# A change to a kernel

A Trainium2 kernel in Tile. Each change is traced through the code before it is run; then its result is given, and at the end why.

## The inputs

From the reference program:

~~~python
D_MODEL = 1024
BATCH = 1
SEQ = 256
DEPTH = 2
SGU_CHUNK = 128
SGU_GROUPS = 4
SGU_WIDTH = 512
SGU_GROUP_W = SGU_WIDTH // SGU_GROUPS
SSM_WIDTH = 512
SSM_GROUP = 16
SSM_GROUPS = SSM_WIDTH // SSM_GROUP
SSM_STATE = 64
DT_MIN = 0.001
DT_MAX = 0.1
ATT_HEADS = 8
HEAD_DIM = 64
ATT_WIDTH = ATT_HEADS * HEAD_DIM
MOBA_BLOCK = 256
MOBA_TOPK = 3
Q_CHUNK = 128
N_BRANCH = 3
IN_COLS = 2 * SGU_WIDTH + SSM_WIDTH + 3 * ATT_WIDTH + N_BRANCH * D_MODEL
D_FF = -(-8 * D_MODEL // (3 * 256)) * 256
DN_ALPHA = (2 * DEPTH) ** 0.25
DN_BETA = (8 * DEPTH) ** -0.25
LN_EPS = 1e-5
NEG_INF = -1e30
kernel_name = "gated_hybrid_gmlp_s5_moba_deepnorm"
~~~

The reference program's inputs, by name, type and shape:

~~~text
x: float32 [1, 256, 1024]
w_in: float32 [2, 1024, 6144]
sgu_ln_g: float32 [2, 512]
sgu_ln_b: float32 [2, 512]
sgu_w: float32 [2, 4, 128, 128]
sgu_b: float32 [2, 4, 128]
ssm_lambda_re: float32 [2, 32, 64]
ssm_lambda_im: float32 [2, 32, 64]
ssm_log_dt: float32 [2, 32]
ssm_b_re: float32 [2, 32, 64, 16]
ssm_b_im: float32 [2, 32, 64, 16]
ssm_c_re: float32 [2, 32, 16, 64]
ssm_c_im: float32 [2, 32, 16, 64]
ssm_d: float32 [2, 512]
glu_w: float32 [2, 512, 512]
glu_b: float32 [2, 512]
w_branch_a: float32 [2, 512, 1024]
w_branch_b: float32 [2, 512, 1024]
w_branch_c: float32 [2, 512, 1024]
w_out: float32 [2, 1024, 1024]
ln1_g: float32 [2, 1024]
ln1_b: float32 [2, 1024]
ffn_w1: float32 [2, 1024, 2816]
ffn_w3: float32 [2, 1024, 2816]
ffn_w2: float32 [2, 2816, 1024]
ln2_g: float32 [2, 1024]
ln2_b: float32 [2, 1024]
~~~

## The kernel

This version passes the check below. Parts that the changes do not touch are left out, as marked.

~~~python
import math
from collections import deque
from contextlib import ExitStack
import concourse.bass as bass
import concourse.tile as tile
from concourse import mybir
from concourse._compat import with_exitstack
from concourse.masks import make_identity
F32 = mybir.dt.float32
F32R = mybir.dt.float32r
I32 = mybir.dt.int32
AF = mybir.ActivationFunctionType
OP = mybir.AluOpType
AX = mybir.AxisListType
P = 128
D = 1024
S = 256
DEPTH = 2
KD = D // P
FFT = 22
ALPHA = (2 * DEPTH) ** 0.25
EPS = 1e-5
GC = 0.044715
GS = math.sqrt(2.0 / math.pi)
# ... lines 25 to 40 stand in the diff
    plan += [("in_as", 3072 + D + 512 * c, q) for c in range(2) for q in range(4)]
    plan += [("glu", m, 0) for m in range(2)]
# ... lines 43 to 59 stand in the diff
class Weights:
    def __init__(self, nc, pool, wts):
        self.nc, self.pool, self.wts = nc, pool, wts
        self.n = DEPTH * NPC
        self.raw, self.split = {}, {}
        self.nr = self.ns = self.at = 0
    def _raw(self, upto):
        while self.nr < min(upto, self.n):
            t = self.pool.tile([P, 1024], F32, tag="raw", name=f"raw{self.nr}", bufs=RAW)
            self.nc.sync.dma_start(t, self.wts[self.nr])
            self.raw[self.nr] = t
            self.nr += 1
    def _split(self, upto):
        nc = self.nc
        while self.ns < min(upto, self.n):
            i = self.ns
            self._raw(i + 1)
            t = self.raw.pop(i)
# ... lines 78 to 84 stand in the diff
            self._raw(i + 1 + LOOK_RAW)
    def get(self, what):
        assert PLAN[self.at % NPC][0] == what, (PLAN[self.at % NPC], what)
        self._split(self.at + 1 + LOOK_SP)
        r = self.split.pop(self.at)
        self.at += 1
        return r
@with_exitstack
def tile_hybrid_trunk(ctx: ExitStack, tc: tile.TileContext, x, xt, wts, prm, sbc, sgw, sgb, lng, sgl, out):
    nc = tc.nc
    V, A, G, T_ = nc.vector, nc.scalar, nc.gpsimd, nc.tensor
# ... lines 96 to 109 stand in the diff
    prs = cp.tile([P, 56 * DEPTH], F32, name="prs")
    nc.sync.dma_start(prs, prm)
    xtmp = [wp.tile([P, 1024], F32, tag="raw", name=f"xt{i}", bufs=RAW) for i in range(2)]
    for t in range(2):
        nc.sync.dma_start(xtmp[t], xt[t])
    W._raw(2)
    ident = cp.tile([P, P], F32, name="ident")
    make_identity(nc, ident)
    dist = cp.tile([P, 384], F32, name="dist")
    G.iota(dist[:, 0:128], pattern=[[-1, 128]], base=0, channel_multiplier=1, allow_small_or_imprecise_dtypes=True)
    G.iota(dist[:, 128:384], pattern=[[-1, 256]], base=128, channel_multiplier=1, allow_small_or_imprecise_dtypes=True)
    G.affine_select(dist[:, 0:128], dist[:, 0:128], pattern=[[-1, 128]], compare_op=OP.is_ge, fill=BIG,
                    base=0, channel_multiplier=1)
    G.affine_select(dist[:, 128:384], dist[:, 128:384], pattern=[[-1, 256]], compare_op=OP.is_ge, fill=BIG,
                    base=128, channel_multiplier=1)
    mhalf = cp.tile([P, 1], F32, name="mhalf")
    G.memset(mhalf, -0.5)
    def split_x(src, t, k0):
        hi = xT[:, 0, k0:k0 + 4, t * P:(t + 1) * P]
        A.activation(hi, src, AF.Copy)
        V.tensor_tensor(xT[:, 1, k0:k0 + 4, t * P:(t + 1) * P], src, hi.bitcast(F32), OP.subtract)
# ... lines 131 to 133 left out
    W._split(2)
    for t in range(2):
        nc.sync.dma_start(xres[t], x[t])
    NS = DEPTH * 16
    par = {n: cp.tile([P, NS], F32, name="par_" + n) for n in ("r", "c", "s", "cr", "ci")}
    d_half = cp.tile([P, 4 * DEPTH], F32, name="d_half")
    gb_half = cp.tile([P, 4 * DEPTH], F32, name="gb_half")
    def ssm_params():
# ... lines 142 to 144 left out
        scr = work("gq", name="scr", bufs=3)
# ... lines 146 to 152 left out
        ta, tb, tcc, td, te, dt, th, em, two, sn = (free.pop() for _ in range(10))
        ti = free.pop().bitcast(I32)
        magic = 12582912.0
        def horner(o, z, cs):
            ts(o, z, cs[0], OP.mult)
            for c in cs[1:]:
                stt(o, o, c, z, OP.add, OP.mult)
        def exp_parts(z):
            ts(ta, z, 89.0, OP.min, -104.0, OP.max)
            ts(tb, ta, 1.0 / math.log(2.0), OP.mult, magic, OP.add)
            ts(tb, tb, magic, OP.subtract)
            stt(ta, tb, -0.693359375, ta, OP.mult, OP.add)
            stt(ta, tb, 2.12194440e-4, ta, OP.mult, OP.add)
            horner(em, ta, [1.0 / math.factorial(k) for k in range(8, 0, -1)])
            ts(tb, tb, 128.0, OP.min, -127.0, OP.max)
            ts(ti, tb, 127.0, OP.add, 8388608.0, OP.mult)
            return ti.bitcast(F32)
        two = exp_parts(ldt)
        stt(dt, em, 1.0, two, OP.add, OP.mult)
# ... lines 172 to 174 left out
        stt(par["r"], em, 1.0, two, OP.add, OP.mult)
        tt(em, em, two, OP.mult)
        stt(em, two, 1.0, em, OP.subtract, OP.add)
        ts(ta, th, 0.5, OP.mult)
        ts(tb, ta, 1.0 / math.pi, OP.mult, magic, OP.add)
        ts(tb, tb, magic, OP.subtract)
        for c in (3.140625, 9.67502593994140625e-4, 1.509957990978376432e-7):
            stt(ta, tb, -c, ta, OP.mult, OP.add)
# ... lines 183 to 185 left out
        stt(sn, sn, 1.0, ta, OP.add, OP.mult)
        horner(td, tb, [(-1) ** k / f(2 * k) for k in range(8, 0, -1)])
        stt(td, td, 1.0, sn, OP.add, OP.mult)
        ts(par["s"], td, 2.0, OP.mult)
        stt(sn, sn, -2.0, sn, OP.mult, OP.mult)
        ts(par["c"], sn, 1.0, OP.add)
        tt(em, em, par["c"], OP.mult)
        tt(em, em, sn, OP.add)
# ... lines 194 to 196 left out
        tt(ta, ta, tb, OP.add)
        V.reciprocal(te, ta)
        tt(ta, em, lre, OP.mult)
        tt(tb, td, lim, OP.mult)
        tt(ta, ta, tb, OP.add)
        tt(par["cr"], ta, te, OP.mult)
        tt(ta, td, lre, OP.mult)
        tt(tb, em, lim, OP.mult)
        tt(ta, ta, tb, OP.subtract)
        tt(par["ci"], ta, te, OP.mult)
    ssm_params()
    cpad = cp.tile([P, 2, 16, 32], F32, name="cpad")
    G.memset(cpad, 0.0)
    def mm(o, l, r, start, stop):
        T_.matmul(o, l, r, start=start, stop=stop, skip_group_check=True)
    def mm3(o, wh, wl, ah, al, start, stop, w_moves):
        prods = ((wh, ah), (wh, al), (wl, ah))
# ... lines 214 to 225 stand in the diff
            h, l = pcs[q]
            for kk in range(2):
                k = 2 * q + kk
                mm3(outs[t], h[:, 512 * kk:512 * kk + 512], l[:, 512 * kk:512 * kk + 512],
                    lhs(0, k, t), lhs(1, k, t), k == 0, k == ktiles - 1, True)
        if order == "kt":
            for q in range(npc):
# ... lines 233 to 244 stand in the diff
        return xT[:, part, k, t * P:(t + 1) * P]
    def w_stationary(what, o):
        h, l = W.get(what)
        for k in range(KD):
            mm3(o, h[:, P * k:P * k + P], l[:, P * k:P * k + P], xT[:, 0, k, :], xT[:, 1, k, :],
                k == 0, k == KD - 1, False)
        tick()
    def gelu2(o, src, half=False):
        shp = list(src.shape)
        sqv = work("gq", name="gq", bufs=3)[:, :math.prod(shp[1:])]
        if len(shp) == 3:
            sqv = sqv.rearrange("p (a b) -> p a b", a=shp[1])
        A.activation(sqv, src, AF.Square, scale=math.sqrt(GC * (4 if half else 1)))
# ... lines 258 to 280 stand in the diff
            V.scalar_tensor_tensor(y[:, c], y[:, c], rs, gb[1][:, c], OP.mult, OP.add)
            if last:
# ... lines 283 to 289 stand in the diff
    def bcast(dst, src, n):
        nc.sync.dma_start(dst, bass.AP(tensor=src.tensor, offset=src.offset, ap=[[0, P], [1, n]]))
    def br_tiles(name):
        return [sp.tile([P, 4, S], F32R, tag="br" + s, name=name + s, bufs=2) for s in "hl"]
    def ssm_prep(l):
        bst = work("tg", name="bst", bufs=4).rearrange("p (c i h) -> p c i h", c=2, i=16)
        nc.sync.dma_start(bst.rearrange("p c i h -> p (c i h)"), sbc[l, 0])
        cst = work("tg", name="cst", bufs=4).rearrange("p (c i h) -> p c i h", c=2, i=16)
        nc.sync.dma_start(cst.rearrange("p c i h -> p (c i h)"), sbc[l, 1])
        bb = sp.tile([P, 2, 16, 32], F32, tag="kT", name="bb")
        G.memset(bb, 0.0)
        bq = work("gq", (P, 2, 16, 16), name="bq", bufs=3)
        lc = slice(16 * l, 16 * l + 16)
        bc = {n: par[n][:, lc].unsqueeze(2).to_broadcast([P, 16, 16]) for n in ("cr", "ci")}
        for c in range(2):
            G.tensor_tensor(bq[:, 0], bst[:, 0], bc["cr" if c == 0 else "ci"], OP.mult)
            G.tensor_tensor(bq[:, 1], bst[:, 1], bc["ci" if c == 0 else "cr"], OP.mult)
            for q in range(2):
                pr = slice(64 * q, 64 * q + 64)
                G.tensor_tensor(bb[pr, c, :, 16 * q:16 * q + 16], bq[pr, 0], bq[pr, 1],
                                OP.subtract if c == 0 else OP.add)
        tab = sp.tile([P, 16, 2, P], F32, tag="tab", name="tab")
# ... lines 312 to 314 left out
        while m < P:
            w = min(16, 256 // m)
            for i in range(0, 16, w):
                ii = slice(i, i + w)
                cm = tab[:, ii, 0:1, m - 1:m].to_broadcast([P, w, 2, m])
                sm = tab[:, ii, 1:2, m - 1:m].to_broadcast([P, w, 2, m])
                n = tab[:, ii, :, m:2 * m]
                u = sp.tile([P, 512], F32, tag="tabt", name="tabt", bufs=1)[:, :w * 2 * m]
                u = u.rearrange("p (i c t) -> p i c t", i=w, c=2)
                E = V if l == 0 and (i // w) % 2 == 0 else G
                E.tensor_tensor(u, tab[:, ii, :, 0:m], sm, OP.mult)
                E.tensor_tensor(n, tab[:, ii, :, 0:m], cm, OP.mult)
                E.tensor_tensor(n[:, :, 0], n[:, :, 0], u[:, :, 1], OP.subtract)
                E.tensor_tensor(n[:, :, 1], n[:, :, 1], u[:, :, 0], OP.add)
            m *= 2
        for c in range(2):
            for q in range(2):
                G.tensor_scalar(cpad[64 * q:64 * q + 64, c, :, 16 * q:16 * q + 16], cst[64 * q:64 * q + 64, c],
                                0.5 if c == 0 else -0.5, None, OP.mult)
# ... lines 334 to 340 stand in the diff
                V.tensor_tensor(bt[1][:, c], b, bt[0][:, c].bitcast(F32), OP.subtract)
# ... lines 342 to 348 stand in the diff
        bcast(sg_g, sgl[l, 0], 512)
        bcast(sg_b, sgl[l, 1], 512)
        wtr = sp.tile([P, 4, P], F32, tag="wtr", name="wtr")
        nc.sync.dma_start(wtr, sgw[l])
        G.affine_select(wtr, wtr, pattern=[[0, 4], [1, P]], compare_op=OP.is_ge, fill=0.0,
# ... lines 354 to 380 stand in the diff
            cs = [tab[:, i, c, :].unsqueeze(1).unsqueeze(1).to_broadcast([P, 2, 2, P]) for c in range(2)]
            a1 = work("sa", (P, 2, 2, P))
            a2 = work("sb", (P, 2, 2, P))
            v = work("sv", (P, 2, 2, P))
            b = b.rearrange("p c (h s) -> p c h s", h=2)
            V.tensor_tensor(a1, b, cs[0], OP.mult)
            V.tensor_tensor(a2, b, cs[1], OP.mult)
            G.tensor_tensor(v[:, 0], a1[:, 0], a2[:, 1], OP.add)
            G.tensor_tensor(v[:, 1], a1[:, 1], a2[:, 0], OP.subtract)
            ss[i] = (cs, v)
        def ssm_scan(i):
            cs, v = ss[i]
            g = work("sg", (P, 2, 2, P), bufs=1)
            rb = par["r"][:, 16 * l + i:16 * l + i + 1].to_broadcast([P, P])
            for c in range(2):
                V.tensor_tensor_scan(g[:, c, 0], rb, v[:, c, 0], 0.0, OP.mult, OP.add)
            ini = sp.tile([P, 2, 2], F32, tag="ini", name="ini", bufs=2)
            e = g[:, :, 0, P - 1]
            V.tensor_scalar(ini[:, 0], e, tab[:, i, 1, P - 1:P], None, OP.mult)
            V.scalar_tensor_tensor(ini[:, 1, 0:1], e[:, 0:1], tab[:, i, 0, P - 1:P], ini[:, 0, 1:2], OP.mult, OP.subtract)
            V.scalar_tensor_tensor(ini[:, 1, 1:2], e[:, 1:2], tab[:, i, 0, P - 1:P], ini[:, 0, 0:1], OP.mult, OP.add)
            for c in range(2):
                V.tensor_tensor_scan(g[:, c, 1], rb, v[:, c, 1], ini[:, 1, c:c + 1], OP.mult, OP.add)
            a1 = work("sa", (P, 2, 2, P))
            a2 = work("sb", (P, 2, 2, P))
            h = work("sv", (P, 2, 2, P))
            V.tensor_tensor(a1, g, cs[0], OP.mult)
            V.tensor_tensor(a2, g, cs[1], OP.mult)
            G.tensor_tensor(h[:, 0], a1[:, 0], a2[:, 1], OP.subtract)
            G.tensor_tensor(h[:, 1], a1[:, 1], a2[:, 0], OP.add)
            ss[i] = h
        ys = {}
        def ssm_y(i):
# ... lines 414 to 420 stand in the diff
                          tile_position=(0, 32 * r))
            if r == 3:
                xh = work("gx", (P, S), bufs=1)
                dd = d_half[:, 4 * l + j:4 * l + j + 1]
# ... lines 425 to 446 stand in the diff
        brc = br_tiles("brc")
        at, atp = {}, {}
# ... lines 449 to 455 stand in the diff
            V.scalar_tensor_tensor(sc, dist, -(2.0 ** -(h + 1)), b[:, 0:384], OP.mult, OP.add)
            st = sp.tile([P, 3, 2], F32, tag="ast", name="ast", bufs=2)
            seg = [sc[:, 0:128], sc[:, 128:384]]
            for i in range(2):
                V.tensor_reduce(st[:, 0, i:i + 1], seg[i], AX.X, OP.max, negate=True)
            for i in range(2):
                A.activation(seg[i], seg[i], AF.Exp, bias=st[:, 0, i:i + 1], accum_out=st[:, 1, i:i + 1])
            V.reciprocal(st[:, 2], st[:, 1])
            for i in range(2):
                G.tensor_scalar(seg[i], seg[i], st[:, 2, i:i + 1], None, OP.mult)
            at[h] = sc
# ... lines 467 to 479 stand in the diff
            T_.matmul(po[:, 0:256], vt[0][:, hc], pt[:, 0:256], start=True, stop=False, skip_group_check=True,
                      tile_position=tp)
            T_.matmul(po[:, 128:256], vt[1][:, hc], pt[:, 256:384], start=False, stop=True, skip_group_check=True,
                      tile_position=tp)
# ... lines 484 to 538 stand in the diff
                A.activation(g, pg[t], AF.Tanh, scale=0.5)
                tg.append(g)
            return tg
        def merge(t, c, tg, ps, first):
            cc = slice(512 * c, 512 * c + 512)
            if first:
                V.scalar_tensor_tensor(merged[t][:, cc], tg, 1.0, ps, OP.add, OP.mult)
            else:
                V.scalar_tensor_tensor(tg, tg, 1.0, ps, OP.add, OP.mult)
# ... lines 548 to 571 stand in the diff
                    mm3(b[:, m, :], h_[:, c0:c0 + P], l_[:, c0:c0 + P], zt[0][:, k, :], zt[1][:, k, :],
                        k == 0, k == 3, False)
            t = work("gq", (P, 2, S), name="gl", bufs=3)
            for m in range(2):
                mi = 2 * m2 + m
                A.activation(t[:, m], b[:, m], AF.Tanh, scale=0.5, bias=gb_half[:, 4 * l + mi:4 * l + mi + 1])
            mc = slice(2 * m2, 2 * m2 + 2)
# ... lines 579 to 621 stand in the diff
        for i in range(2):
            bcast(gb2[i], lng[l, 1, i], D)
        def swi(o, p1, p3):
            t = work("sa", name="swt")
            V_in = t.rearrange("p (a b) -> p a b", a=p1.shape[1]) if len(p1.shape) == 3 else t
# ... lines 627 to 639 stand in the diff
            hh = work("sb", name="hh")
# ... lines 641 to 668 stand in the diff
            if i % 2 == 0:
                hc = br_tiles("hc")
            hh = work("sb", (P, 2, S), name="hh2")
            swi(hh, pp[0], pp[1])
            s = slice(2 * (i % 2), 2 * (i % 2) + 2)
            A.activation(hc[0][:, s, :], hh, AF.Copy, scale=0.5)
# ... lines 675 to 695 stand in the diff
    a = {k: np.asarray(v) for k, v in inp.items()}
    f = np.float32
    r = {}
    x = a["x"][0]
    r["x"] = np.ascontiguousarray(x.reshape(2, P, D))
    r["xt"] = np.ascontiguousarray(x.reshape(2, P, KD, P).transpose(0, 3, 2, 1).reshape(2, P, D))
    wts = np.empty((DEPTH * NPC, P, 1024), f)
    n = 0
    def act_st(w, c, q):
        return w[256 * q:256 * q + 256, c:c + 512].reshape(2, P, 512).transpose(1, 0, 2).reshape(P, 1024)
    def w_st(w, c):
        return w[:, c:c + P].reshape(-1, P, P).transpose(1, 0, 2).reshape(P, -1)
    for l in range(DEPTH):
        for what, c, q in PLAN:
            if what == "in_as":
                v = act_st(a["w_in"][l], c, q)
            elif what == "in_ws":
                v = w_st(a["w_in"][l], c)
            elif what in ("bra", "brb", "brc"):
                v = act_st(a["w_branch_" + what[2]][l], c, q)
            elif what == "glu":
                v = np.concatenate([w_st(a["glu_w"][l], P * (2 * c + m)) for m in range(2)], 1)
            elif what == "out":
                v = act_st(a["w_out"][l], c, q)
            elif what in ("w1as", "w3as"):
                v = act_st(a["ffn_" + what[:2]][l], c, q)
            elif what in ("w1", "w3"):
                v = w_st(a["ffn_" + what][l], P * c)
# ... lines 724 to 728 left out
    def states(z):
        return z.reshape(DEPTH, 16, P).transpose(2, 0, 1).reshape(P, DEPTH * 16)
    def chans(z):
        return z.reshape(DEPTH, 4, P).transpose(2, 0, 1).reshape(P, DEPTH * 4)
# ... lines 733 to 735 left out
    b = np.stack([a["ssm_b_re"], a["ssm_b_im"]], 1).reshape(DEPTH, 2, 16, P, 16).transpose(0, 3, 1, 2, 4)
    c = np.stack([a["ssm_c_re"], a["ssm_c_im"]], 1).reshape(DEPTH, 2, 16, 2, 16, 64)
    c = c.transpose(0, 3, 5, 1, 2, 4).reshape(DEPTH, P, 2, 16, 16)
    r["sbc"] = np.ascontiguousarray(np.stack([b, c], 1).reshape(DEPTH, 2, P, 512))
    r["sgw"] = np.ascontiguousarray(a["sgu_w"].transpose(0, 3, 1, 2))
    r["sgb"] = np.ascontiguousarray(a["sgu_b"].reshape(DEPTH, 512))
# ... lines 742 to 745 left out
def kernel(**inputs):
# ... lines 747 to 753 left out
    for name in _ARGS:
        v = data[name]
        arrays[f"in_{name}_dram"] = v
        args.append(nc.dram_tensor(f"in_{name}_dram", v.shape, _mybir.dt.from_np(v.dtype), kind="ExternalInput").ap())
    args.append(nc.dram_tensor("out_0_dram", (S, D), _mybir.dt.float32, kind="ExternalOutput").ap())
# ... lines 759 to 761 left out
    return r.results[0]["out_0_dram"].reshape(1, S, D)
~~~

## The check

Each version is built for the chip and then run in the instruction-level simulator with its race detector on. The run must end, and the outputs must be finite and agree with the reference within bounds. A version can fail by a data race, a semaphore race, a deadlock, NaN or inf, wrong values, a read of memory that it has not written, or a refusal by the build. The simulator fills memory that was never written with NaN and refuses most reads of bytes that still belong to an earlier tile. Tile gives a tile its slot at its first write; tiles of one tag take their slots in the order in which the code first writes them, while other ready work may be reordered; a deadlock over slots is found when the kernel is built.

## Change 1, to the kernel above

~~~diff
--- before.py
+++ after.py
@@ -25,16 +25,23 @@
 BIG = 2.56e32
 RAW, NSP = 4, 6
 LOOK_RAW, LOOK_SP = 4, 2
-POOL_LO = 0
+SSM_AT, SSM_STEP = 8, 2.7
+ATT_AT, ATT_STEP, ATT_LAG = 24, 1.7, 1.5
+ON_POOL = (2, 3, 72, 73)
+MANUAL = True
+W2_STEP = (3, 2, 2, 2, 2, 2, 2, 2, 1)
+def on_pool(i):
+    i %= NPC
+    return i in ON_POOL or 8 <= i < 56 and i % 3 == 2
 def piece_plan():
     plan = []
     plan += [("in_as", 2560, q) for q in range(4)]
     plan += [("in_ws", 1024 + P * m, 0) for m in range(4)]
+    plan += [("in_as", 512, q) for q in range(4)]
+    plan += [("in_ws", P * m, 0) for m in range(4)]
     plan += [("in_ws", 2048 + P * m, 0) for m in range(4)]
     plan += [("in_ws", 1536 + P * m, 0) for m in range(4)]
-    plan += [("in_as", 512, q) for q in range(4)]
-    plan += [("in_ws", P * m, 0) for m in range(4)]
-    for b in (2, 0):
+    for b in (0, 2):
         for c in range(2):
             plan += [("in_as", 3072 + b * D + 512 * c, q) for q in range(4)]
             plan += [("br" + "abc"[b], 512 * c, q) for q in range(2)]
@@ -43,17 +50,13 @@
     plan += [("brb", 512 * c, q) for c in range(2) for q in range(2)]
     plan += [("out", 512 * c, q) for c in range(2) for q in range(4)]
     plan += [("w1as", 0, q) for q in range(4)] + [("w3as", 0, q) for q in range(4)]
-    w2next = 0
+    done = 0
     for i in range(9):
         m = 4 + 2 * i
         plan += [("w1", m, 0), ("w1", m + 1, 0), ("w3", m, 0), ("w3", m + 1, 0)]
-        if i == 0:
-            plan += [("w2", kk, 0) for kk in range(4)]
-            w2next = 4
-        else:
-            plan += [("w2", kk, 0) for kk in range(w2next, w2next + 2)]
-            w2next += 2
-    plan += [("w2", kk, 0) for kk in range(w2next, FFT)]
+        plan += [("w2", kk, 0) for kk in range(done, done + W2_STEP[i])]
+        done += W2_STEP[i]
+    plan += [("w2", kk, 0) for kk in range(done, FFT)]
     return plan
 PLAN = piece_plan()
 NPC = len(PLAN)
@@ -78,7 +81,7 @@
             hi = self.pool.tile([P, 1024], F32R, tag="whi", name=f"whi{i}", bufs=NSP)
             lo = self.pool.tile([P, 1024], F32R, tag="wlo", name=f"wlo{i}", bufs=NSP)
             nc.scalar.activation(hi, t, AF.Copy)
-            eng = nc.gpsimd if POOL_LO and i % POOL_LO == POOL_LO - 1 else nc.vector
+            eng = nc.gpsimd if on_pool(i) else nc.vector
             eng.tensor_tensor(lo, t, hi.bitcast(F32), OP.subtract)
             self.split[i] = (hi, lo)
             self.ns += 1
@@ -96,14 +99,18 @@
     cp = ctx.enter_context(tc.tile_pool(name="cp", bufs=1))
     wp = ctx.enter_context(tc.tile_pool(name="wp", bufs=1))
     sp = ctx.enter_context(tc.tile_pool(name="sp", bufs=1))
-    ps_acc = ctx.enter_context(tc.tile_pool(name="psacc", bufs=4, space=bass.MemoryType.PSUM))
-    ps_mm = ctx.enter_context(tc.tile_pool(name="psmm", bufs=4, space=bass.MemoryType.PSUM))
+    psum = ctx.enter_context(tc.tile_pool(name="pp", bufs=1, space=bass.MemoryType.PSUM))
     def work(tag, shape=(P, 512), name=None, bufs=2):
         return sp.tile(list(shape), F32, tag=tag, name=name or tag, bufs=bufs)
-    def acc(name):
-        return ps_acc.tile([P, 512], F32, tag="acc", name=name)
-    def mmb(name):
-        return ps_mm.tile([P, 512], F32, tag="mm", name=name)
+    if MANUAL:
+        ctx.enter_context(tc.manual_schedule())
+    turn = {}
+    def bank(group, name):
+        n = turn.get(group, 0)
+        turn[group] = n + 1
+        return psum.tile([P, 512], F32, tag=f"b{group[n % len(group)]}", name=name)
+    AS, WS, SD, PY, ACC = (0, 1, 2), (3, 4), (5, 6), (7,), (0, 1, 2, 7)
+    FF, XT, PV = (3, 4, 5, 6), (5, 6), (4,)
     W = Weights(nc, wp, wts)
     xT = cp.tile([P, 2, KD, S], F32R, name="xT")
     xres = [cp.tile([P, D], F32, name=f"xres{t}") for t in range(2)]
@@ -214,12 +221,15 @@
         for n, (w, a) in enumerate(prods):
             l, r = (a, w) if w_moves else (w, a)
             mm(o, l, r, start and n == 0, stop and n == 2)
-    side = deque()
-    def tick(n=1):
-        for _ in range(n):
-            if side:
-                side.popleft()()
-    def act_stationary(what, lhs, ktiles, outs, order="kt", ticks=1):
+    side = []
+    def at_piece(n, f):
+        side.append((n, len(side), f))
+        side.sort(key=lambda e: e[:2])
+    def tick():
+        n = W.at % NPC or NPC
+        while side and side[0][0] <= n:
+            side.pop(0)[2]()
+    def act_stationary(what, lhs, ktiles, outs, order="kt", mid=None):
         npc = ktiles // 2
         pcs = []
         def go(q, t):
@@ -233,12 +243,14 @@
                 pcs.append(W.get(what))
                 go(q, 0)
                 go(q, 1)
-                tick(ticks)
+                tick()
         else:
             for q in range(npc):
                 pcs.append(W.get(what))
                 go(q, 0)
-                tick(ticks)
+                tick()
+            if mid:
+                mid()
             for q in range(npc):
                 go(q, 1)
     def x_lhs(part, k, t):
@@ -258,23 +270,24 @@
         V.scalar_tensor_tensor(sqv, sqv, 1.0, src, OP.add, OP.mult)
         A.activation(sqv, sqv, AF.Tanh, scale=GS * (2 if half else 1))
         V.scalar_tensor_tensor(o, sqv, 1.0, src, OP.add, OP.mult)
-    def rstd_of(y, n, eps, name):
-        st = sp.tile([P, 2, 6], F32, tag="bst", name="bst", bufs=2)
-        for i in range(n // 512):
-            V.bn_stats(st[:, i, :], y[:, 512 * i:512 * i + 512])
+    def rstd_of(st, eps):
         mv = sp.tile([P, 2], F32, tag="mv", name="mv", bufs=2)
-        V.bn_aggr(mv, st[:, :n // 512, :])
+        V.bn_aggr(mv, st)
         ve = sp.tile([P, 1], F32, tag="ve", name="ve", bufs=2)
         G.tensor_scalar(ve, mv[:, 1:2], eps, None, OP.add)
         rs = sp.tile([P, 1], F32, tag="rs", name="rs", bufs=2)
         G.tensor_tensor(rs, ve, mhalf, OP.pow)
         return mv[:, 0:1], rs
-    def layer_norm(t, pss, gb, last):
+    lns = {}
+    def ln_half(t, h, ps):
+        c = slice(512 * h, 512 * h + 512)
+        if h == 0:
+            lns[t] = sp.tile([P, 2, 6], F32, tag="bst", name="bst", bufs=2)
+        V.scalar_tensor_tensor(xres[t][:, c], xres[t][:, c], ALPHA, ps, OP.mult, OP.add)
+        V.bn_stats(lns[t][:, h, :], xres[t][:, c])
+    def ln_fin(t, gb, last):
         y = xres[t]
-        for h in range(2):
-            c = slice(512 * h, 512 * h + 512)
-            V.scalar_tensor_tensor(y[:, c], y[:, c], ALPHA, pss[h], OP.mult, OP.add)
-        mu, rs = rstd_of(y, D, EPS, "ln")
+        mu, rs = rstd_of(lns.pop(t), EPS)
         for h in range(2):
             c = slice(512 * h, 512 * h + 512)
             V.scalar_tensor_tensor(y[:, c], y[:, c], mu, gb[0][:, c], OP.subtract, OP.mult)
@@ -283,7 +296,7 @@
                 nc.sync.dma_start(out[t * P:(t + 1) * P, c], y[:, c])
     def x_transpose(t):
         for h in range(2):
-            b = mmb("xtp").rearrange("p (k s) -> p k s", k=4)
+            b = bank(XT, "xtp").rearrange("p (k s) -> p k s", k=4)
             for k in range(4):
                 T_.transpose(b[:, k, :], xres[t][:, 512 * h + P * k:512 * h + P * k + P], ident)
             split_x(b, t, 4 * h)
@@ -334,7 +347,7 @@
         def b_transpose():
             bt = [cp.tile([P, 2, 4, P], F32R, tag="bt" + s, name="bt" + s) for s in "hl"]
             for c in range(2):
-                b = mmb("btp").rearrange("p (j s) -> p j s", j=4)
+                b = bank(WS, "btp").rearrange("p (j s) -> p j s", j=4)
                 for j in range(4):
                     T_.transpose(b[:, j, :], bb[:, c, 4 * j:4 * j + 4, :].rearrange("p i h -> p (i h)"), ident)
                 A.activation(bt[0][:, c], b, AF.Copy)
@@ -342,7 +355,9 @@
             return bt
         return b_transpose, tab
     prep = ssm_prep(0)
+    late = None
     for l in range(DEPTH):
+        turn.clear()
         b_transpose, tab = prep
         sg_g = work("tg", name="sg_g", bufs=4)
         sg_b = work("tg", name="sg_b", bufs=4)
@@ -354,27 +369,27 @@
                         base=0, channel_multiplier=-1)
         sgbt = sp.tile([P, 4, P], F32, tag="sgbt", name="sgbt")
         bcast(sgbt.rearrange("p g t -> p (g t)"), sgb[l], 512)
-        pv = [acc(f"pv{t}") for t in range(2)]
-        act_stationary("in_as", x_lhs, KD, pv, order="tk")
+        pv = [bank(AS, f"pv{t}") for t in range(2)]
+        act_stationary("in_as", x_lhs, KD, pv, order="tk", mid=late)
         vt = [sp.tile([P, 512], F32, tag=f"vt{t}", name=f"vt{t}") for t in range(2)]
         for t in range(2):
             A.activation(vt[t], pv[t], AF.Copy)
         uT = [sp.tile([P, 4, S], F32R, tag="uT" + s, name="uT" + s) for s in "hl"]
         for m2 in range(2):
-            b = mmb("pu").rearrange("p (m s) -> p m s", m=2)
+            b = bank(WS, "pu").rearrange("p (m s) -> p m s", m=2)
             for m in range(2):
                 w_stationary("in_ws", b[:, m, :])
             uh = uT[0][:, 2 * m2:2 * m2 + 2, :]
             A.activation(uh, b, AF.Copy)
             V.tensor_tensor(uT[1][:, 2 * m2:2 * m2 + 2, :], b, uh.bitcast(F32), OP.subtract)
         bt = b_transpose()
-        zt = br_tiles("z")
+        zt = []
         zf = sp.tile([P, 4, S], F32, tag="zf", name="zf")
         ss = {}
         def ssm_bu(i):
             j, r = divmod(i, 4)
             rr = slice(32 * r, 32 * r + 32)
-            b = mmb("pbu").rearrange("p (c s) -> p c s", c=2)
+            b = bank(SD, "pbu").rearrange("p (c s) -> p c s", c=2)
             for c in range(2):
                 mm3(b[:, c, :], bt[0][rr, c, j, :], bt[1][rr, c, j, :], uT[0][rr, j, :], uT[1][rr, j, :],
                     True, True, False)
@@ -414,7 +429,7 @@
             j, r = divmod(i, 4)
             h = ss.pop(i)
             if r == 0:
-                ys[j] = mmb("py")
+                ys[j] = bank(PY, "py")
             o = ys[j][32 * r:32 * r + 32, 0:S]
             for c in range(2):
                 T_.matmul(o, cpad[:, c, i, :], h[:, c].rearrange("p h s -> p (h s)"), start=c == 0, stop=c == 1, skip_group_check=True,
@@ -425,22 +440,53 @@
                 V.scalar_tensor_tensor(xh, uT[0][:, j, :].bitcast(F32), dd, ys[j][:, 0:S], OP.mult, OP.add)
                 V.scalar_tensor_tensor(xh, uT[1][:, j, :].bitcast(F32), dd, xh, OP.mult, OP.add)
                 gelu2(zf[:, j, :], xh, half=True)
-                A.activation(zt[0][:, j, :], zf[:, j, :], AF.Copy)
-                V.tensor_tensor(zt[1][:, j, :], zf[:, j, :], zt[0][:, j, :].bitcast(F32), OP.subtract)
-        for i in range(19):
-            if i < 16:
-                side.append(lambda i=i: ssm_bu(i))
-            def rest(i=i):
-                if 1 <= i <= 16:
-                    ssm_scan(i - 1)
-                if i >= 3:
-                    ssm_y(i - 3)
-            side.append(rest)
+        def z_split(j):
+            if not zt:
+                zt.extend(br_tiles("z"))
+            A.activation(zt[0][:, j, :], zf[:, j, :], AF.Copy)
+            V.tensor_tensor(zt[1][:, j, :], zf[:, j, :], zt[0][:, j, :].bitcast(F32), OP.subtract)
+        for i in range(16):
+            at_piece(SSM_AT + SSM_STEP * i, lambda i=i: ssm_bu(i))
+            at_piece(SSM_AT + SSM_STEP * (i + 0.5), lambda i=i: ssm_scan(i))
+            at_piece(SSM_AT + SSM_STEP * (i + 1.2), lambda i=i: ssm_y(i))
+        for j in range(4):
+            at_piece(max(37 + j, SSM_AT + SSM_STEP * (4 * j + 4.2)), lambda j=j: z_split(j))
+        psv = [bank(AS, f"psv{t}") for t in range(2)]
+        act_stationary("in_as", x_lhs, KD, psv)
+        vv = sp.tile([P, 2, 512], F32, tag="mrg", name="vv", bufs=2)
+        for t in range(2):
+            y = vv[:, t, :]
+            gelu2(y, psv[t])
+            st = sp.tile([P, 2, 6], F32, tag="bst", name="bst", bufs=2)
+            V.bn_stats(st[:, 0, :], y)
+            mu, rs = rstd_of(st[:, 0:1, :], 4 * EPS)
+            V.scalar_tensor_tensor(y, y, mu, sg_g, OP.subtract, OP.mult)
+            V.scalar_tensor_tensor(y, y, rs, sg_b, OP.mult, OP.add)
+        uu = sp.tile([P, 4, S], F32, tag="mrg", name="uu", bufs=2)
+        for m2 in range(2):
+            b = bank(WS, "psu").rearrange("p (m s) -> p m s", m=2)
+            for m in range(2):
+                w_stationary("in_ws", b[:, m, :])
+            gelu2(uu[:, 2 * m2:2 * m2 + 2, :], b)
+        bra = br_tiles("bra")
+        def sgu_mix(t):
+            b = bank(SD, "pmx").rearrange("p (g t) -> p g t", g=4)
+            for g in range(4):
+                T_.matmul(b[:, g, :], vv[:, t, P * g:P * g + P], wtr[:, g, :], start=True, stop=True,
+                          skip_group_check=True)
+            tm = work("gq", (P, 4, P), name="sgm", bufs=3)
+            V.tensor_tensor(tm, b, sgbt, OP.add)
+            tcs = slice(t * P, t * P + P)
+            V.scalar_tensor_tensor(tm, uu[:, :, tcs], 0.5, tm, OP.mult, OP.mult)
+            A.activation(bra[0][:, :, tcs], tm, AF.Copy)
+            V.tensor_tensor(bra[1][:, :, tcs], tm, bra[0][:, :, tcs].bitcast(F32), OP.subtract)
+        at_piece(20, lambda: sgu_mix(0))
+        at_piece(22, lambda: sgu_mix(1))
         kT = sp.tile([P, 4, S], F32, tag="kT", name="kT")
         qT = sp.tile([P, 4, S], F32, tag="qT", name="qT")
         for dst, sc in ((kT, 1.0), (qT, 0.125)):
             for m2 in range(2):
-                b = mmb("pkq").rearrange("p (m s) -> p m s", m=2)
+                b = bank(WS, "pkq").rearrange("p (m s) -> p m s", m=2)
                 for m in range(2):
                     w_stationary("in_ws", b[:, m, :])
                 A.activation(dst[:, 2 * m2:2 * m2 + 2, :], b, AF.Copy, scale=sc)
@@ -449,7 +495,7 @@
         def att_s(h):
             m, o = divmod(h, 2)
             rr = slice(64 * o, 64 * o + 64)
-            b = mmb("pss")
+            b = bank(SD, "pss")
             T_.matmul(b[:, 0:128], qT[rr, m, 0:P], kT[rr, m, 0:P], start=True, stop=True, skip_group_check=True)
             T_.matmul(b[:, 128:384], qT[rr, m, P:S], kT[rr, m, :], start=True, stop=True, skip_group_check=True)
             sc = work("as", (P, 384))
@@ -467,13 +513,13 @@
         def att_v(h):
             m, o = divmod(h, 2)
             sc = at.pop(h)
-            b = mmb("ppt")
+            b = bank(SD, "ppt")
             for i in range(3):
                 T_.transpose(b[:, P * i:P * i + P], sc[:, P * i:P * i + P], ident)
             pt = work("at", (P, 384), bufs=1)
             A.activation(pt, b[:, 0:384], AF.Copy)
             if o == 0:
-                atp[m] = mmb("ppv")
+                atp[m] = bank(PV, "ppv")
             po = atp[m][64 * o:64 * o + 64]
             hc = slice(64 * h, 64 * h + 64)
             tp = (0, 64 * o)
@@ -484,55 +530,13 @@
             if o == 1:
                 A.activation(brc[0][:, m, :], atp[m][:, 0:S], AF.Copy)
                 V.tensor_tensor(brc[1][:, m, :], atp[m][:, 0:S], brc[0][:, m, :].bitcast(F32), OP.subtract)
-        side2 = []
-        for h in range(9):
-            def f(h=h):
-                if h < 8:
-                    att_s(h)
-                if h >= 1:
-                    att_v(h - 1)
-            side2.append(f)
-        old = list(side)
-        side.clear()
-        while old or side2:
-            if old:
-                side.append(old.pop(0))
-            if side2:
-                side.append(side2.pop(0))
-        psv = [acc(f"psv{t}") for t in range(2)]
-        act_stationary("in_as", x_lhs, KD, psv, ticks=2)
-        vv = sp.tile([P, 2, 512], F32, tag="mrg", name="vv", bufs=2)
-        for t in range(2):
-            y = vv[:, t, :]
-            gelu2(y, psv[t])
-            mu, rs = rstd_of(y, 512, 4 * EPS, "sg")
-            V.scalar_tensor_tensor(y, y, mu, sg_g, OP.subtract, OP.mult)
-            V.scalar_tensor_tensor(y, y, rs, sg_b, OP.mult, OP.add)
-        uu = sp.tile([P, 4, S], F32, tag="mrg", name="uu", bufs=2)
-        for m2 in range(2):
-            b = mmb("psu").rearrange("p (m s) -> p m s", m=2)
-            for m in range(2):
-                w_stationary("in_ws", b[:, m, :])
-                tick()
-            gelu2(uu[:, 2 * m2:2 * m2 + 2, :], b)
-        bra = br_tiles("bra")
-        def sgu_mix(t):
-            b = mmb("pmx").rearrange("p (g t) -> p g t", g=4)
-            for g in range(4):
-                T_.matmul(b[:, g, :], vv[:, t, P * g:P * g + P], wtr[:, g, :], start=True, stop=True,
-                          skip_group_check=True)
-            tm = work("gq", (P, 4, P), name="sgm", bufs=3)
-            V.tensor_tensor(tm, b, sgbt, OP.add)
-            tcs = slice(t * P, t * P + P)
-            V.scalar_tensor_tensor(tm, uu[:, :, tcs], 0.5, tm, OP.mult, OP.mult)
-            A.activation(bra[0][:, :, tcs], tm, AF.Copy)
-            V.tensor_tensor(bra[1][:, :, tcs], tm, bra[0][:, :, tcs].bitcast(F32), OP.subtract)
-        for t in range(2):
-            side.insert(2 + 4 * t, lambda t=t: sgu_mix(t))
-        merged = [None, None]
+        for h in range(8):
+            at_piece(ATT_AT + ATT_STEP * h, lambda h=h: att_s(h))
+            at_piece(ATT_AT + ATT_STEP * h + ATT_LAG, lambda h=h: att_v(h))
+        merged = [sp.tile([P, D], F32, tag="mrg", name=f"mg{t}", bufs=2) for t in range(2)]
         def gates(c):
-            pg = [acc(f"pg{t}") for t in range(2)]
-            act_stationary("in_as", x_lhs, KD, pg, ticks=1)
+            pg = [bank(AS, f"pg{t}") for t in range(2)]
+            act_stationary("in_as", x_lhs, KD, pg)
             tg = []
             for t in range(2):
                 g = work("tg", name=f"tg{t}", bufs=4)
@@ -548,24 +552,19 @@
                 G.tensor_tensor(merged[t][:, cc], merged[t][:, cc], tg, OP.add)
         def br_lhs(br):
             return lambda part, k, t: br[part][:, k, t * P:(t + 1) * P]
-        for n, (b, br) in enumerate((("c", brc), ("a", bra))):
+        for n, (b, br) in enumerate((("a", bra), ("c", brc))):
             for c in range(2):
                 tg = gates(c)
-                pb = [acc(f"pb{t}") for t in range(2)]
-                if n == 0 and c == 0:
-                    while side and len(side) > 0 and any_att(side):
-                        tick()
-                    merged = [sp.tile([P, D], F32, tag="mrg", name=f"mg{t}", bufs=2) for t in range(2)]
-                act_stationary("br" + b, br_lhs(br), 4, pb, ticks=1)
+                pb = [bank(AS, f"pb{t}") for t in range(2)]
+                act_stationary("br" + b, br_lhs(br), 4, pb)
                 for t in range(2):
                     merge(t, c, tg[t], pb[t], n == 0)
         tgb = [gates(c) for c in range(2)]
-        while side:
-            tick()
+        assert not side
         brb = br_tiles("brb")
         for m2 in range(2):
             h_, l_ = W.get("glu")
-            b = mmb("pglu").rearrange("p (m s) -> p m s", m=2)
+            b = bank(WS, "pglu").rearrange("p (m s) -> p m s", m=2)
             for m in range(2):
                 for k in range(4):
                     c0 = (4 * m + k) * P
@@ -579,43 +578,44 @@
             V.scalar_tensor_tensor(t, t, 1.0, zf[:, mc, :], OP.add, OP.mult)
             A.activation(brb[0][:, mc, :], t, AF.Copy, scale=0.5)
             V.scalar_tensor_tensor(brb[1][:, mc, :], t, 0.5, brb[0][:, mc, :].bitcast(F32), OP.mult, OP.subtract)
-        pcs = []
-        pb = {}
-        for t in range(2):
-            for c in range(2):
-                pb[t, c] = acc(f"pbb{t}{c}")
-                for q in range(2):
-                    if t == 0:
-                        pcs.append(W.get("brb"))
-                    h_, l_ = pcs[2 * c + q]
-                    for kk in range(2):
-                        k = 2 * q + kk
-                        cs = slice(512 * kk, 512 * kk + 512)
-                        mm3(pb[t, c], h_[:, cs], l_[:, cs], brb[0][:, k, t * P:(t + 1) * P],
-                            brb[1][:, k, t * P:(t + 1) * P], k == 0, k == 3, True)
-                merge(t, c, tgb[c][t], pb[t, c], False)
         def m_transpose(t, h):
-            b = mmb("mtp").rearrange("p (k s) -> p k s", k=4)
+            b = bank(WS, "mtp").rearrange("p (k s) -> p k s", k=4)
             for k in range(4):
                 T_.transpose(b[:, k, :], merged[t][:, 512 * h + P * k:512 * h + P * k + P], ident)
             ks, tcs = slice(4 * h, 4 * h + 4), slice(t * P, t * P + P)
             A.activation(xT[:, 0, ks, tcs], b, AF.Copy, scale=0.5)
             V.scalar_tensor_tensor(xT[:, 1, ks, tcs], b, 0.5, xT[:, 0, ks, tcs].bitcast(F32), OP.mult, OP.subtract)
-        for t in range(2):
-            for h in range(2):
-                m_transpose(t, h)
+        pcs = []
+        def branch_b(t, c):
+            o = bank(AS, f"pbb{t}{c}")
+            for q in range(2):
+                if t == 0:
+                    pcs.append(W.get("brb"))
+                h_, l_ = pcs[2 * c + q]
+                for kk in range(2):
+                    k = 2 * q + kk
+                    cs = slice(512 * kk, 512 * kk + 512)
+                    mm3(o, h_[:, cs], l_[:, cs], brb[0][:, k, t * P:(t + 1) * P],
+                        brb[1][:, k, t * P:(t + 1) * P], k == 0, k == 3, True)
+            merge(t, c, tgb[c][t], o, False)
+        branch_b(0, 0)
+        branch_b(0, 1)
+        branch_b(1, 0)
+        m_transpose(0, 0)
+        branch_b(1, 1)
+        m_transpose(0, 1)
         gb1 = [sp.tile([P, D], F32, tag="mrg", name=f"ln1{i}", bufs=2) for i in range(2)]
         for i in range(2):
             bcast(gb1[i], lng[l, 0, i], D)
-        po = {}
         for c in range(2):
-            o2 = [acc(f"po{t}{c}") for t in range(2)]
-            act_stationary("out", x_lhs, KD, o2, order="tk")
+            o2 = [bank(AS, f"po{t}{c}") for t in range(2)]
+            act_stationary("out", x_lhs, KD, o2, order="tk",
+                           mid=(lambda: (m_transpose(1, 0), m_transpose(1, 1))) if c == 0 else None)
             for t in range(2):
-                po[t, c] = o2[t]
+                ln_half(t, c, o2[t])
         for t in range(2):
-            layer_norm(t, [po[t, 0], po[t, 1]], gb1, False)
-            x_transpose(t)
+            ln_fin(t, gb1, False)
+        x_transpose(0)
         if l + 1 < DEPTH:
             prep = ssm_prep(l + 1)
         gb2 = [sp.tile([P, D], F32, tag="mrg", name=f"ln2{i}", bufs=2) for i in range(2)]
@@ -627,13 +627,14 @@
             A.activation(V_in, p1, AF.Tanh, scale=0.5)
             V.scalar_tensor_tensor(V_in, V_in, 1.0, p1, OP.add, OP.mult)
             V.tensor_tensor(o, V_in, p3, OP.mult)
+        turn.clear()
         hT = {}
         h0 = br_tiles("h0")
         for i in range(4):
             hT[i] = (h0, i)
-        p1 = [mmb(f"p1{t}") for t in range(2)]
-        act_stationary("w1as", x_lhs, KD, p1, order="tk")
-        p3 = [mmb(f"p3{t}") for t in range(2)]
+        p1 = [bank(FF, f"p1{t}") for t in range(2)]
+        act_stationary("w1as", x_lhs, KD, p1, order="tk", mid=lambda: x_transpose(1))
+        p3 = [bank(FF, f"p3{t}") for t in range(2)]
         act_stationary("w3as", x_lhs, KD, p3, order="tk")
         hs = []
         for t in range(2):
@@ -641,28 +642,28 @@
             swi(hh, p1[t], p3[t])
             hs.append(hh)
         for t in range(2):
-            b = mmb("htp").rearrange("p (k s) -> p k s", k=4)
+            b = bank(XT, "htp").rearrange("p (k s) -> p k s", k=4)
             for k in range(4):
                 T_.transpose(b[:, k, :], hs[t][:, P * k:P * k + P], ident)
             tcs = slice(t * P, t * P + P)
             A.activation(h0[0][:, :, tcs], b, AF.Copy, scale=0.5)
             V.scalar_tensor_tensor(h0[1][:, :, tcs], b, 0.5, h0[0][:, :, tcs].bitcast(F32), OP.mult, OP.subtract)
-        a2 = {(t, c): acc(f"f{t}{c}") for t in range(2) for c in range(2)}
-        def w2_tok(kk, t, pc):
+        a2 = {(t, c): bank(ACC, f"f{t}{c}") for t in range(2) for c in range(2)}
+        def w2_part(kk, t, c, pc):
             tiles, i = hT[kk]
-            for c in range(2):
-                cs = slice(512 * c, 512 * c + 512)
-                mm3(a2[t, c], pc[0][:, cs], pc[1][:, cs], tiles[0][:, i, t * P:(t + 1) * P],
-                    tiles[1][:, i, t * P:(t + 1) * P], kk == 0, kk == FFT - 1, True)
+            cs = slice(512 * c, 512 * c + 512)
+            mm3(a2[t, c], pc[0][:, cs], pc[1][:, cs], tiles[0][:, i, t * P:(t + 1) * P],
+                tiles[1][:, i, t * P:(t + 1) * P], kk == 0, kk == FFT - 1, True)
         def w2_piece(kk):
             pc = W.get("w2")
             for t in range(2):
-                w2_tok(kk, t, pc)
+                for c in range(2):
+                    w2_part(kk, t, c, pc)
         done = 0
         for i in range(9):
             pp = []
             for w in ("w1", "w3"):
-                b = mmb("p" + w).rearrange("p (m s) -> p m s", m=2)
+                b = bank(FF, "p" + w).rearrange("p (m s) -> p m s", m=2)
                 for m in range(2):
                     w_stationary(w, b[:, m, :])
                 pp.append(b)
@@ -675,21 +676,21 @@
             V.scalar_tensor_tensor(hc[1][:, s, :], hh, 0.5, hc[0][:, s, :].bitcast(F32), OP.mult, OP.subtract)
             for k in range(2):
                 hT[4 + 2 * i + k] = (hc, 2 * (i % 2) + k)
-            for _ in range(4 if i == 0 else 2):
+            for _ in range(W2_STEP[i]):
                 w2_piece(done)
                 done += 1
         last = []
-        for kk in range(done, FFT):
-            last.append(W.get("w2"))
-            w2_tok(kk, 0, last[-1])
-        for kk in range(done, FFT):
-            w2_tok(kk, 1, last[kk - done])
         for t in range(2):
-            layer_norm(t, [a2[t, 0], a2[t, 1]], gb2, l == DEPTH - 1)
-            if l < DEPTH - 1:
-                x_transpose(t)
-def any_att(side):
-    return True
+            for c in range(2):
+                for n, kk in enumerate(range(done, FFT)):
+                    if t == c == 0:
+                        last.append(W.get("w2"))
+                    w2_part(kk, t, c, last[n])
+                ln_half(t, c, a2[t, c])
+            ln_fin(t, gb2, l == DEPTH - 1)
+        if l < DEPTH - 1:
+            x_transpose(0)
+            late = lambda: x_transpose(1)
 _ARGS = ["x", "xt", "wts", "prm", "sbc", "sgw", "sgb", "lng", "sgl"]
 def layout(inp):
     import numpy as np
~~~

### Trace

1. Hunks in order.
 - Constants and plan: `SSM_AT`, `ATT_AT`, `W2_STEP`, `on_pool`. SGU pieces move ahead of k/q, branch a goes ahead of c, and w2 pieces are spread.
 - Split: the `lo` engine may be GpSimd.
 - PSUM: two pools of 4 become eight tags `b0`..`b7`, one buffer each. `tc.manual_schedule()` is entered.
 - `side` becomes a sorted list keyed on piece number, and `mid` hooks are added.
 - LayerNorm is split into `ln_half`/`ln_fin` (tag `bst`).
 - SSM, z, SGU and attention are re-timed (tags `sv`, `brh`/`brl`, `as`, `mrg`).
 - Branch b, `m_transpose`, `out`, FFN and the tail are reordered, and `x_transpose(1)` is deferred.

2. Plan indices per layer:
 - 0-3 pv, 4-7 u, 8-11 psv, 12-15 psu, 16-19 k, 20-23 q.
 - 24-29 and 30-35 branch a, 36-41 and 42-47 branch c, 48-55 the b gates, 56-57 glu, 58-61 brb, 62-69 out, 70-77 w1as/w3as.
 - Then 9·4 + 22 = 58 pieces, so NPC = 136.

 The `get` calls follow this order: a before c, and `W2_STEP` sums to 18, leaving 18..21 for the tail. `layout` walks the same `PLAN`, so the data follow.

3. PSUM: `psum.tile([P, 512], F32, tag=f"b{...}")` is 2 KiB, one bank, and eight tags fill the eight banks. Is a bank demanded while its old tile still has later accesses?
 - AS: pv 0,1; psv 2,0; pg 1,2; pb 0,1. Each pair is read by its copy, gelu2, tanh or merge before reuse.
 - WS: pu, btp, psu and pkq alternate 3,4 and are evacuated at once.
 - SD: every `pbu`, `pmx`, `pss` and `ppt` is read inside its own closure.
 - PY: `ys[j]` opens at r=0 and ends at r=3, with no other bank 7 user until the FFN.
 - PV: bank 4 is held from `att_v(even)` to `att_v(odd)`, during pieces 25..38, where no WS call occurs.

 None of these overlap.

4. FFN banks after `turn.clear()`: p1 is 3,4. `mid` x_transpose(1) takes 5,6 and is evacuated before p3 takes 5,6. htp takes 5,6 after `swi` has read p3. The loop cycles 3,4 then 5,6. The accumulators sit on 0,1,2,7, where the `po` tiles and the last `py` are already read. They are disjoint from FF and XT through the loop.

5. Callback order. The sequence is bu(i) at 8+2.7i, scan +1.35, bu(i+1) +2.7, y(i) +3.24, scan(i+1) +4.05. Tag `sv` has two buffers: v0 in slot 0, h0 in slot 1, v1 in slot 0 after scan(0), and h1 in slot 1 after y(0). The same alternation holds at i=8 and i=15. y(15) and z_split(3) both compute to 51.74. If equal, the second key `len(side)` puts y first (47 before 51), and z's sum does not round lower. They run at W.at=52, and `assert not side` comes after 56.

6. Attention: registration follows the q loop, so att_s(0) runs at W.at=25 with qT and kT complete. v0 precedes s1 (25.5, 25.7), and likewise s7 at 36, v7 at 38. Tag `as` never holds more than its two buffers. brc's first matmul is at piece 40, after v7.

7. Tags `brh`/`brl`, two buffers. bra is first written at 20 and brc at 28. z is first written at 37, after bra's last read at piece 35. brb follows brc (47), h0 follows z, and hc0 follows brb. hc1 is first written at i=2, and h0's last piece kk=3 runs at i=1. hc2 at i=4 needs kk=7, used at i=3. hc3 at i=6 needs kk=11, at i=5. hc4 at i=8 needs kk=15, at i=7. All close.

8. Weight splits: `NSP`=6. A "tk" call holds four pieces plus two looked ahead, which is six. Branch b holds 58..61 plus 62,63. The tail holds 18..21 plus two. The seventh write follows the last use in each case. GpSimd's `lo` operands are `t`, `hi` and `lo`, all in SBUF, so the PSUM ban is not met.

9. Tag `mrg`, two buffers: vv and uu are last read in sgu_mix(1) at 22, and merged is first written after piece 29. Then `bcast(gb1[i], ...)` stands before the `out` calls, while `mid=(lambda: (m_transpose(1, 0), m_transpose(1, 1)))` still reads `merged[1]` afterwards. gb1[0] can take merged[0], whose last read is m_transpose(0,1). gb1[1] must wait for the later PE reads of merged[1]. Does a cycle arise on the sync queue, where weight loads follow that DMA?

10. At that point piece 61 has been fetched, so pieces through 63 are split. `self._raw(i + 1 + LOOK_RAW)` with i=63 has issued raws through 67. `out` c=0 fetches 62..65, which splits 64..67, all on raws issued before the stalled DMA. The t=0 matmuls, the ACT splits and both transposes therefore complete without raw 68. merged[1] is released, then gb1[1] and raw 68 go out. gb1 is first read in `ln_fin`, after both `out` calls. With each engine kept in its own order there is no cycle. If manual scheduling instead allocated in one strict global order, the build would stop here. The printed code does not settle that.

11. `mid` data: `out` t=0 reads xT columns 0:128, written by m_transpose(0,0) and (0,1). Columns 128:256 are written before `go(q, 1)`. The gates' reads of the old xT precede. w1as and the next layer's pv have the same shape with x_transpose(0) first and x_transpose(1) in `mid`. `late` is None in layer 0, and xres[1] is not changed in between.

12. LayerNorm: both columns of `bst` are written by `ln_half(t,0)` and `(t,1)` before `bn_aggr(mv, st)`. At most two `bst` tiles live at once, and the SGU passes only `st[:, 0:1, :]`, which it wrote. Tag `tg`, four buffers: tgb holds exactly four, and sg_g and sg_b are dead before the first gates call.

13. The remaining single-buffer tags. bb shares `kT`: prep(l+1) writes after att_s(7), and kT is rewritten after b_transpose. tab and cpad are rewritten after y(15). No early write is found.

14. Weighing: banks, tags, written halves and plan order all agree. The riskiest new access is the gb1[1] broadcast into merged[1]'s slot. Raws already issued through 67 let the transposes finish first. The residual risk is a build deadlock there under a stricter manual schedule. The forecast is that the version passes.

Verdict before the run: it passes the check (chance of passing: 66 in 100).

### Result

The version passed the check.

## Why change 1 passed

A near version deadlocked:

~~~text
DeadlockException: Deadlock detected!
Tile xtp_7245 (needed by I-7246, InstMatmult from kernel.py::301) is waiting for a slot of tag 'b5' of pool 'pp' (bufs=1); all of that tag's slots are held by p10_7195.
Tile raw216_7289 (needed by I-7290, InstDMACopy from kernel.py::72) is waiting for a slot of tag 'raw' of pool 'wp' (bufs=4); all of that tag's slots are held by raw212_7201, raw213_7213, raw214_7225, raw215_7237.
If the tiles on a line above must be live at the same time, raise bufs= for their tag or give some of them another tag.
  line 758, in kernel: with _tile.TileContext(nc) as tc:
~~~

From that version to this one:

~~~diff
--- before.py
+++ after.py
@@ -358,4 +358,5 @@
     late = None
     for l in range(DEPTH):
+        turn.clear()
         b_transpose, tab = prep
         sg_g = work("tg", name="sg_g", bufs=4)
@@ -627,4 +628,5 @@
             V.scalar_tensor_tensor(V_in, V_in, 1.0, p1, OP.add, OP.mult)
             V.tensor_tensor(o, V_in, p3, OP.mult)
+        turn.clear()
         hT = {}
         h0 = br_tiles("h0")
~~~

The PSUM bank rotation could break most easily. `FF, XT, PV = (3, 4, 5, 6), (5, 6), (4,)` makes FF share b5 and b6 with XT, one buffer per tag. `mid=lambda: x_transpose(1)` runs between the two halves of p1, so p10, the half already written by then, must not sit on b5 or b6.

FF draws 2 for p1, 2 for p3 and 18 in the loop: 22 per layer, and 22 % 4 = 2. Without a clear, layer 1 starts at index 2, so p10 takes b5. The transpose then needs b5. But p10 is released only after its last reads, the tanh and the first `scalar_tensor_tensor` of `swi`. Neither reads p3, but the code writes both after `mid`, so with each engine kept in code order under `tc.manual_schedule()` they stand behind `split_x`, which needs the blocked transposes. The message says this: `xtp_7245` waits for b5, held by `p10_7195`. raw216 is 136 + 80, which is layer 1; it waits behind raw212 to raw215, whose splits come later.

The lines that differ are the two `turn.clear()` calls. In the passing code the one before `hT = {}` restarts FF at index 0, putting p1 on b3, b4 and p3 on b5, b6 after the transposes. By the counts either call alone would restart FF for layer 1; that was not run. The rule is slot ownership in the builder, from the message; no program reaches a chip.

The trace in hindsight. The forecast was right. Step 4 decided it: after `turn.clear()` "p1 is 3,4", `mid` takes 5,6 and is evacuated before p3. It did not count the 22 draws that make the clear necessary, and step 14 ranked the `gb1[1]` broadcast as riskier. The pass settles the doubt of step 10 about a stricter allocation order at that broadcast. Step 5 asserted without proof that "z's sum does not round lower"; 15 + 1.2 and 12 + 4.2 round to the same double, so the second key, 47 before 51, orders them.

To carry over. When single-buffer PSUM tags are dealt in rotation and two groups share banks, count the draws per layer modulo the group's length, and check the second layer's starting bank against any work inserted while that tile is still open.
